# A change to a kernel

A Trainium2 kernel in raw Bass. Each change is traced through the code before it is run; then its result is given, and at the end why.

## The inputs

From the reference program:

~~~python
D_MODEL = 1024
BATCH = 1
SEQ = 256
DEPTH = 1
M_HEADS = 4
M_HEAD_DIM = 128
M_WIDTH = M_HEADS * M_HEAD_DIM
M_CHUNK = 128
CONV_WIDTH = 4
N_HEADS = 8
N_KV_GROUPS = 2
N_REP = N_HEADS // N_KV_GROUPS
N_HEAD_DIM = 64
N_WIDTH = N_HEADS * N_HEAD_DIM
N_KV_WIDTH = N_KV_GROUPS * N_HEAD_DIM
CMP_BLOCK = 32
CMP_STRIDE = 16
CMP_HIDDEN = 2 * N_HEAD_DIM
SEL_BLOCK = 64
SEL_TOPK = 16
WINDOW = 512
NSA_Q_BLOCK = 64
REL_BUCKETS = 32
REL_MAX_DIST = 1024
N_BRANCH = 2
BRANCH_WIDTH = 512
D_FF = -(-8 * D_MODEL // (3 * 256)) * 256
RMS_EPS = 1e-6
BIG = 1e9
IN_SIZES = (M_WIDTH, M_WIDTH, M_WIDTH, M_WIDTH, M_HEADS, M_HEADS,
            N_WIDTH, 6 * N_KV_WIDTH, 3 * N_HEADS, N_BRANCH * D_MODEL)
D_IN_TOTAL = sum(IN_SIZES)
MEM_LEN = 256
EPS = 1e-6
GLA_HEADS = 4
GLA_DK = D_MODEL // 8
GLA_DV = D_MODEL // 4
GLA_GATE_RANK = 16
GLA_GATE_TEMP = 16.0
GLA_CHUNK = 64
DSA_HEADS = 8
DSA_KV_HEADS = 2
DSA_HEAD_DIM = 128
IDX_HEADS = 8
IDX_DIM = 64
IDX_TOPK_MAX = 256
Q_BLOCK = 128
def setup_inputs(seed=0):
    out = dict(first_inputs(seed))
    for name, value in second_inputs(seed + 1).items():
        if name != "x":
            out[name + "_2"] = value
    return out
def setup_inputs(seed=0):
    import zlib
    import numpy as np
    out = dict(_drawn_inputs(seed))
    spreads = {}
    factors = {'g_mlstm_head': 5.229,
     'g_mem_2': 8.0,
     'b_gla_a2_2': 3.368,
     'gla_norm_2': 45.553,
     'dsa_q_norm_2': 38.992,
     'dsa_k_norm_2': 35.07,
     'idx_k_norm_2': 19.335,
     'mem_q_norm_2': 8.0,
     'mem_k_norm_2': 8.0,
     'b_r1_2': 64.0,
     'b_r2_2': 48.096,
     'g_ffn_2': 8.0}
    for name, (base, spread) in spreads.items():
        noise = np.random.default_rng([zlib.crc32(name.encode()), seed]).standard_normal(out[name].shape)
        drawn = base * np.exp(spread * noise) if base else spread * noise
        out[name] = jnp.asarray(drawn.astype(out[name].dtype))
    for name, factor in factors.items():
        out[name] = (out[name] * factor).astype(out[name].dtype)
    return out
~~~

## The kernel

This version passes the check below. Parts that the changes do not touch are left out, as marked.

~~~python
from contextlib import ExitStack
import math
import numpy as np
import concourse.bass as bass
from concourse import mybir
F32 = mybir.dt.float32
F32R = mybir.dt.float32r
ALU = mybir.AluOpType
ACT = mybir.ActivationFunctionType
AX = mybir.AxisListType
P = 128
T = 256
TT = T // P
D = 1024
KT = D // P
EPS = 1e-6
NEG = -1e30
SW = 256
RAW = 4
HI = 3
# ... lines 21 to 75 left out
    after = (i[None, :] > i[:, None]).astype(f)
# ... lines 77 to 92 left out
class Count:
    def __init__(self, sem, plan):
        self.sem, self.plan, self.n = sem, plan, 0
    def did(self, *step):
        self.n += 1
        self.plan[step] = self.n
        return self.sem, 1
    def done(self, *step):
        return self.sem, self.plan.get(step, 1)
def program(nc, dram, out, plan):
    ctx = ExitStack()
    first_ctx, second_ctx = ExitStack(), ExitStack()
    def sb(name, shape, dtype=F32, into=None):
        return (into or ctx).enter_context(nc.sbuf_tensor(name, shape, dtype))
    def sem(name):
        return ctx.enter_context(nc.semaphore(name))
    def count(name):
        return Count(sem(name), plan.setdefault(name, {}))
    def spread(ap, *dims):
        return bass.AP(tensor=ap.tensor, offset=ap.offset, ap=[list(ap.ap[0])] + [list(d) for d in dims])
    def along(ap, n):
        return spread(ap, (ap.ap[-1][0], ap.shape[-1]), (0, n))
    ident = sb("ident", [P, P])
    tri = sb("tri", [P, P])
    tri64 = sb("tri64", [P, P])
    with ExitStack() as into:
        mask_after = sb("mask_after", [P, P], into=into)
        mask_before = sb("mask_before", [P, P], into=into)
    tri_r = sb("tri_r", [P, P], F32R)
    ones_r = sb("ones_r", [P, P], F32R)
    causal = sb("causal", [P, T])
    ones = sb("ones", [P, P])
    minus_half = sb("minus_half", [P, 32])
    rows = sb("rows", [P, 2, P])
# ... lines 127 to 136 stand in the diff
    raw_ctx.close()
    w_lo = sb("w_lo", [P, RAW, KT, SW], F32R)
    w_hi = sb("w_hi", [P, HI, KT, SW], F32R)
    bank = [ctx.enter_context(nc.psum_tensor(f"bank{b}", [P, 512], F32)) for b in range(8)]
    def place(offset, name, shape, dtype=F32):
        with ExitStack() as into:
            if offset:
                sb("before_" + name, [P, offset // 4], into=into)
            return sb(name, shape, dtype, into=into)
    VECTORS = [
        [("b_qk", 8), ("b_nq", 4), ("b_merge", 16), ("b_kv", 4), ("conv", 32),
         ("g_head", 4), ("g_ffn", 8), ("pe", 32)],
        [("g_mix2", 8), ("g_mem", 8), ("g_dq", 1), ("g_dk", 1), ("g_ik", 1), ("g_mq", 2), ("g_mk", 2),
         ("g_gla", 2), ("b_gate", 24), ("g_ffn2", 8)],
    ]
    ROW = {}
    for tile, vectors in enumerate(VECTORS):
        at = 0
        for name, n in vectors:
            ROW[name] = (tile, at)
            at += n
    NROWS = [sum(n for _, n in v) for v in VECTORS]
    def col(name, i=0):
        tile, at = ROW[name]
        return cols[:, tile, at + i:at + i + 1]
    KB = 1024
    strip = place(0, "strip", [P, NH, T])
    rows_mix = place(0, "rows_mix", [KT, P])
    mixT_hi = place(64, "mixT_hi", [P, KT, T], F32R)
    w_cmp1 = place(8 * KB, "w_cmp1_sb", [P, 2, CMP_PAIRS, P])
    blk = place(24 * KB, "blk", [P, 2, CMP_PAIRS, NG, NCMP])
    cmp_in = place(24 * KB + 3840, "cmp_in", [P, 2, NG, T + 1])
# ... lines 169 to 201 left out
    sb("below_first", [P, AT // 4], into=first_ctx)
    def one(name, shape, dtype=F32):
        return sb(name, shape, dtype, into=first_ctx)
# ... lines 205 to 211 left out
    b_fg = one("b_fg", [P, MH])
    b_conv = one("b_conv", [P, 8])
    gate_in = one("gate_in", [P, TT, NSMALL])
    nsa_gate = one("nsa_gate", [P, TT, 3 * NH])
    fz = one("fz", [P, TT, MH])
    fa = one("fa", [P, TT, MH])
    fe = one("fe", [P, TT, MH])
    lf = one("lf", [P, TT, MH])
    bc = one("bc", [P, 2, TT, MH])
    cc = one("cc", [P, TT, MH])
    cm = one("cm", [P, TT, MH])
    cx = one("cx", [P, MH])
    m1 = one("m1", [P, MH])
    mm = one("mm", [P, TT, MH])
    w_st = one("w_st", [P, 3, MH])
    em = one("em", [P, TT, MH])
    den = one("den", [P, TT, MH])
    hss = one("hss", [P, TT, MH])
    hid = one("hid", [P, 2, NG * NCMP])
    kcT = one("kcT", [P, NG * NCMP])
    vc = one("vc", [NCMP, NG, ND])
    lc = one("lc", [P, TT, NH, NCMP])
    ec = one("ec", [P, TT, NH, NCMP])
    mc = one("mc", [P, TT, NH])
    sc = one("sc", [P, TT, NH])
    pcT = sig[0:NCMP, :, :].rearrange("p a b -> p (a b)").rearrange("p (t h q) -> p t h q", t=TT, h=NH)
    lg = xn[:, :, :].rearrange("p t (h k) -> p t h k", h=NREP)
    mx = one("mx", [P, 2, NREP])
    sm = one("sm", [P, 2, NREP])
    aT = qk[:, :, :].rearrange("p (b t h) (i q) -> p b t (h i) q", b=2, t=TT, i=2)
    def lg_nsa(u):
        return lg2[:, :, :] if u % 3 == 2 else lg[:, u % 3, :, :]
# ... lines 244 to 249 stand in the diff
    small2 = place(8 * KB, "small2", [P, KT, NSMALL2])
    small2_parts = place(8 * KB + 2816, "small2_parts", [P, KT, 2, NSMALL2], F32R)
    small3 = place(8 * KB, "small3", [P, KT, R_])
    APART = [0, 0, 0, 64, 64, 64, 64, 64, 256, 256, 320]
    EIGHT = [8 * KB + 8448 + 4608 + 8 * KB * i + APART[i] for i in range(11)]
    mem = place(EIGHT[0], "mem", [P, TT, D])
    mkT = place(EIGHT[0], "mkT", [P, 8, T])
    cum = place(EIGHT[0], "cum", [P, GH, T])
    ex = place(EIGHT[0] + 4 * KB, "ex", [P, GH, T])
    EXTRA = EIGHT[10] + 8 * KB
    score = place(EXTRA, "score", [P, TT, T])
    pick = place(EXTRA + 2 * KB, "pick", [P, TT, T])
    iqT = place(EIGHT[3] + 4 * KB, "iqT", [P, 4, T])
    gate_of = [gated] + [place(at, f"gate{at}", [P, 2, T]) for at in (4 * KB, 6 * KB, 8 * KB + 4352, 8 * KB + 6400)]
    dkT = place(EIGHT[0] + 4 * KB, "dkT", [P, DG, T])
    g_fin = place(EIGHT[1], "g_fin", [P, D])
    probT = place(EIGHT[1] + 4 * KB, "probT", [P, TT, 4, P])
    mergedT = place(EIGHT[1], "mergedT", [P, KT, T])
    mem_sq = place(12 * KB, "mem_sq", [P, TT, D])
    memT_hi, memT_lo = (place((36 + 8 * i) * KB, "memT_" + n, [P, KT, T], F32R) for i, n in enumerate(("hi", "lo")))
    mqT = place(EIGHT[2], "mqT", [P, 8, T])
    ki = place(EIGHT[2], "ki", [P, GH, T])
    ke_tok = place(EIGHT[2] + 4 * KB, "ke_tok", [P, TT, GH, P])
    dk = place(EIGHT[2], "dk", [P, TT, DG * DD])
    dv = place(EIGHT[2] + 2 * KB, "dv", [P, TT, DG * DD])
    gqk = place(EIGHT[3], "gqk", [P, 8, T])
    o_g_hi = place(EIGHT[3], "o_g_hi", [P, KT, T], F32R)
    mk = place(EIGHT[4], "mk", [P, TT, EH * ED])
    o_m_lo = place(EIGHT[4], "o_m_lo", [P, KT, T], F32R)
    merged_lo = place(EIGHT[4], "merged_lo", [P, KT, T], F32R)
    mv = place(EIGHT[5], "mv", [P, TT, EH * ED])
    state01 = place(EIGHT[5], "state01", [P, 2, GH, GV])
# ... lines 282 to 306 left out
    w_lo_more = [place(EIGHT[i], f"w_lo{i}", [P, KT, SW], F32R) for i in (0, 2, 8, 9)]
    w_hi_more = [place(EIGHT[i] - 64, f"w_hi{i}", [P, KT, SW], F32R) for i in (7, 10)]
# ... lines 309 to 318 left out
    onehot = xT_hi[:, 0:5, :].rearrange("p a b -> p (a b)").rearrange("p (t g s) -> p t g s", t=TT, g=NT)
    onehotT = xT_lo[:, 0, :]
# ... lines 321 to 325 left out
    sb("below_second", [P, (8 * KB + 8448) // 4], into=second_ctx)
    def two(name, shape, dtype=F32):
        return sb(name, shape, dtype, into=second_ctx)
# ... lines 329 to 335 left out
    r_one = two("r_one", [P, 2, TT, 4])
    one_g = two("one_g", [P, TT, 4], F32R)
    r_el = two("r_el", [P, TT, 4])
    r_s = two("r_s", [P, 8, TT])
    slot_key = two("slot_key", [P, TT, NT])
    weigh_r = two("weigh_r", [P, TT, 1 + PERG])
    weigh_s = two("weigh_s", [P, NT, 1 + PERG])
    weigh_u = two("weigh_u", [P, NT, PERG])
    over = two("over", [P, NGRP])
    over_g = two("over_g", [P, 1])
    over_i = two("over_i", [P, 1], mybir.dt.int32)
    row_i = two("row_i", [P, TT], mybir.dt.uint32)
    decay = two("decay", [P, GH, T // GCHUNK])
    narrow = two("narrow", [P, TT, NSMALL2])
    ik2 = two("ik2", [P, TT, 2, IDIM])
    ikT = two("ikT", [P, T])
    best = two("best", [P, TT, 8])
    smx = two("smx", [P, 2, 4])
    ssm = two("ssm", [P, 2, 4])
    second_ctx.close()
    ikw = narrow[:, :, GRANK:]
    loads = {n: sem("load_" + n) for n in ("x", "mix", "first", "ident", "const", "rows", "rows2", "broadcast", "rel", "small", "cmp", "broadcast2", "rev", "copies", "strip", "twice", "mem", "second",
                                          "narrow", "router", "g_fin", "y_rows", "y_back")}
    slab_loaded = [sem(f"slab_loaded{r}") for r in range(2 * RAW)]
    slab_used = sem("slab_used")
    w_hi_ready = sem("w_hi_ready")
    w_lo_ready = sem("w_lo_ready")
    bank_read = [sem("bank0_read"), sem("bank1_read")]
    stored = sem("stored")
    setup_pe, setup_vec, setup_act, setup_pool = (count("setup_" + e) for e in ("pe", "vec", "act", "pool"))
    norm_pe, norm_vec, norm_act, norm_pool = (count("norm_" + e) for e in ("pe", "vec", "act", "pool"))
    wide_pe = count("wide_pe")
    in1_pe, in1_vec, in1_act = (count("in1_" + e) for e in ("pe", "vec", "act"))
# ... lines 369 to 374 stand in the diff
    ff_hidden = sem("ff_hidden")
    b2_pe, b2_vec, b2_act, b2_pool = (count("second_" + e) for e in ("pe", "vec", "act", "pool"))
    moe_pe, moe_vec, moe_act, moe_pool = (count("moe_" + e) for e in ("pe", "vec", "act", "pool"))
    FILL = {0: 3, 2: 4, 4: 5, 5: 6, 6: 7}
    PC_BANK = (7, 6, 7, 3)
    STREAM = [("qk", "w_in", C_MQ, 4), ("nq", "w_in", C_NQ, 2), ("kv", "w_in", C_KV, 3),
              ("vo", "w_in", C_MV, 4), ("merge", "w_in", C_MERGE, 8),
              ("branch", "w_branch", 0, 4), ("out", "w_out", 0, 4), ("memk", "w_mem_kv_2", 0, 2),
              ("ffn", None, 0, 3 * (FF // SW) + 1), ("memk2", "w_mem_kv_2", 2 * SW, 1),
              ("memkv", "w_mem_kv_2", 4 * SW, 4), ("iq", "w_in_2", B_IQ, 2), ("mq", "w_in_2", B_MQ, 4), ("gqk", "w_in_2", B_GQ, 4),
              ("gvg", "w_in_2", B_GV, 8), ("dkv", "w_in_2", B_DKV, 2), ("dq", "w_in_2", B_DQ, 4)]
    BRANCHES = [("mem", 2, "w_o_mem_2"), ("gla", 0, "w_o_gla_2"), ("dsa", 1, "w_o_dsa_2")]
    PAIRS = [(b, j) for b in range(3) for j in range(4)]
    EARLY = 5
    def gate_slab(i):
        (name, z, _), j = BRANCHES[PAIRS[i][0]], PAIRS[i][1]
        return f"gate_{name}{j}", "w_in_2", B_GATE + z * D + j * SW, 1
    def o_slab(i):
        (name, _, w_o), j = BRANCHES[PAIRS[i][0]], PAIRS[i][1]
        return f"o_{name}{j}", w_o, j * SW, 1
    STREAM += [gate_slab(i) for i in range(EARLY)] + [o_slab(i) for i in range(EARLY)]
    for i in range(EARLY, len(PAIRS)):
        STREAM += [gate_slab(i), o_slab(i)]
    STREAM += [("out2", "w_out_2", 0, 4), ("moe", None, 0, 3 * NU)]
    SLAB, at = {}, 0
    for name, _, _, n in STREAM:
        SLAB[name] = at
        at += n
    SLABS = at
    LOADS = [2 if s in (SLAB["kv"] + 1, SLAB["kv"] + 2) else 1 for s in range(SLABS)]
    MOE = SLAB["moe"]
    MOE_ORDER = []
    for u in range(NU):
# ... lines 408 to 421 left out
    LOWS = [w_lo[:, r, :, :] for r in range(RAW)] + [v[:, :, :] for v in w_lo_more]
    HIGHS = [w_hi[:, r, :, :] for r in range(HI)] + [v[:, :, :] for v in w_hi_more]
# ... lines 424 to 459 left out
    def slab_out(eng, name, j=0):
        eng.wait_ge(slab_used, SLAB[name] + j + 1)
# ... lines 462 to 474 left out
    def high(act, end):
        for s in range(split["hi"], end):
            act.wait_ge(*loaded(s))
            if HI <= s < MOE + HI:
                act.wait_ge(slab_used, s - HI + 1)
            elif MOE + HI <= s < MOE + MORE_HI:
                act.wait_ge(*moe_pe.done("gather", KT - 1))
            elif s >= HI:
                act.wait_ge(slab_used, s - MORE_HI + 1)
            for k in halves(s):
                act.activation(HIGHS[HI_SLOT[s]][:, k, :], RAWS[SLOT[s]][:, k, :], ACT.Copy).then_inc(w_hi_ready, 1)
# ... lines 486 to 495 left out
    def split_lo(vec, name, j=0):
# ... lines 497 to 501 left out
    def second_half(pe, s):
        pe.wait_ge(w_lo_ready, parts_of(s, 1))
# ... lines 504 to 509 left out
    def w_parts(s):
        return HIGHS[HI_SLOT[s]], LOWS[SLOT[s]]
    def slab_rows(pe, s, operand, ready=None, out=None, start=0, end=KT, inside={}, columns=range(2)):
        for n in columns:
            for k in range(start, end):
                if n == 0 and k in inside:
                    inside[k]()
                if ready and n == 0:
                    ready(k)
                if n == 0 and k == max(start, KT // 2):
                    second_half(pe, s)
                ins = product(pe, out[n] if out else half(s, n),
                              [([w[:, k, n * P:(n + 1) * P] for w in w_parts(s)], [v[:, k, :] for v in operand])],
                              k == start, k == end - 1)
        return ins
    def slab_tokens(pe, s, operand, ready=None, steps=None):
        for t, k in steps or [(t, k) for t in range(TT) for k in range(KT)]:
            if ready and t == 0:
                ready(k)
            if t == 0 and k == KT // 2:
                second_half(pe, s)
            ins = product(pe, half(s, t),
                          [([v[:, k, t * P:(t + 1) * P] for v in operand], [w[:, k, :] for w in w_parts(s)])],
                          k == 0 and (t == 0 or steps is None), k == KT - 1, skip_group_check=steps is not None)
        return ins
    def slab_wide(pe, s, operand, ready=None):
        for t in range(TT):
            if t and not SECOND[s] and s in BANKED and BANKED[s] + 1 >= 2:
                pe.wait_ge(bank_read[tokens_bank(s, t)], 2 * ((BANKED[s] + 1) // 2))
            for i in range(KT // 2):
                k = i + KT // 2 * SECOND[s]
                if ready and t == 0:
                    ready(k)
                if t == 0 and i == KT // 4:
                    second_half(pe, s)
                ins = product(pe, bank[tokens_bank(s, t)][:, :],
                              [([v[:, k, t * P:(t + 1) * P] for v in operand],
                                [w.rearrange("p (k a) c -> p k (a c)", a=2)[:, i, :] for w in w_parts(s)])],
                              k == 0, k == KT - 1, skip_group_check=True)
# ... lines 549 to 551 left out
    def tile_out(eng, s, t):
        if t:
            eng.wait_ge(slab_used, s + 1)
# ... lines 555 to 557 left out
    def slabs(pe, name, kind, operand, start=0, end=4, ready=None):
        for j in range(start, end):
            slab_in(pe, SLAB[name] + j)
            kind(pe, SLAB[name] + j, operand, ready if j == start else None).then_inc(slab_used, 1)
    def narrow_parts_hi(act, name, src, parts, *ready):
        for w in ready:
            act.wait_ge(*w)
        act.activation(parts[:, :, 0, :], src[:, :, :], ACT.Copy).then_inc(*norm_act.did("narrow", name))
# ... lines 566 to 569 left out
    def narrow_product(pe, name, dst, parts, operand, n):
        pe.wait_ge(*norm_vec.done("narrow", name))
        for t in range(TT):
            for k in range(KT):
                x_hi, x_lo = (v[:, k, t * P:(t + 1) * P] for v in operand)
                pe.matmul(dst[:, t * 2 * n:(t + 1) * 2 * n], x_hi, parts[:, k, :, :], start=(k == 0), stop=False,
                          skip_group_check=True)
                ins = pe.matmul(dst[:, t * 2 * n:t * 2 * n + n], x_lo, parts[:, k, 0, :], start=False,
                                stop=(k == KT - 1), skip_group_check=True)
# ... lines 579 to 582 left out
    def norm_square(act, name, src, *ready, to=None):
        for w in ready:
# ... lines 585 to 600 left out
    def norm_scale(vec, name, src, dst=None, meanwhile=None):
# ... lines 602 to 613 left out
    def turn(pe, name, src, n, *ready):
        for w in ready:
# ... lines 616 to 621 left out
    def turned(act, name, n, dst, gain):
        for k in range(n):
            act.wait_ge(*norm_pe.done("turn", name, k | 1 if k | 1 < n else k))
            act.activation(dst[:, k, :], bank[4 + k // 2][:, (k % 2) * T:(k % 2 + 1) * T], ACT.Copy,
# ... lines 626 to 718 left out
    def attend_act(act, name, rstd, store, meanwhile):
# ... lines 720 to 734 left out
        for n, (tt, g) in enumerate(units):
# ... lines 736 to 740 left out
            for kt in range(2 if name == "mem" else tt + 1):
                act.wait_ge(*b2_pe.done("probT", name, tt, g, kt))
                act.activation((probT if name == "mem" else probT2)[:, kt, :, :],
                               turn_bank(name, n, kt)[:, :].rearrange("p (h q) -> p h q", h=4), ACT.Copy)\
# ... lines 745 to 747 left out
    def norm_turn(pe, name, *ready):
        turn(pe, name, xn, KT, norm_vec.done("scale", name, TT - 1), *ready)
    def norm_gain(act, name, gain, hi):
        act.wait_ge(*setup_vec.done("cols", ROW[gain][0]))
        turned(act, name, KT, hi, lambda k: col(gain, k))
    def norm_low(vec, name, gain, hi, lo):
        turned_lo(vec, name, KT, hi, lo, lambda k: col(gain, k))
    flat_sq = sq[:, :, :].rearrange("p a b -> p (a b)")
    def head_sums(vec, name, size, *ready):
        for w in ready:
            vec.wait_ge(*w)
        sums = s_head[name][:, :]
        vec.tensor_reduce(sums, flat_sq[:, 0:sums.shape[-1] * size].rearrange("p (n d) -> p n d", d=size), AX.X, ALU.add)\
           .then_inc(*norm_vec.did("sum", name))
        vec.wait_ge(*norm_vec.done("sum", name))
        vec.tensor_scalar(sums, sums, 1.0 / size, EPS, ALU.mult, ALU.add).then_inc(*norm_vec.did("mean", name))
    def head_scale(vec, name, src, size):
        vec.wait_ge(*norm_pool.done("root", name))
        grouped = src.rearrange("p t n -> p (t n)").rearrange("p (n d) -> p n d", d=size)
        vec.tensor_tensor(grouped, grouped, along(s_head[name][:, :], size), ALU.mult)\
           .then_inc(*norm_vec.did("scaled", name))
    def head_root(pool, name):
        sums = s_head[name][:, :]
        pool.wait_ge(*norm_vec.done("mean", name))
        pool.tensor_tensor(sums, sums, minus_half[:, 0:sums.shape[-1]], ALU.pow).then_inc(*norm_pool.did("root", name))
    UNITS = {"ffn": (FF // SW, 0)}
    def gate_at(name, e):
        return 3 * e - 1 if e else 0
    def up_at(name, e):
        return 3 * e if e else 1
    def down_at(name, e):
        n = UNITS[name][0]
        return 3 * e + 4 if e < n - 1 else 3 * n
    def units_pe(pe, name, ready, before_last=None):
        n, base = UNITS[name]
        def rows_(j, b, sem_, least, ready=None):
            s = SLAB[name] + j
# ... lines 785 to 791 stand in the diff
            if e == 0:
                evicted(pe, SLAB["memk"] + 1)
            pe.wait_ge(ff_hidden, base + e + 1)
            wh, wl = (w.rearrange("p (n a) c -> p n (a c)", n=2) for w in w_parts(s))
            second_half(pe, s)
            for b in range(4):
                t, c = b // 2, (b % 2) * 512
                ins = product(pe, bank[b][:, :],
                              [([h[:, m, t * P:(t + 1) * P] for h in (h_hi, h_lo)],
# ... lines 801 to 815 stand in the diff
        n, base = UNITS[name]
        for e in range(n):
            slab_out(act, name, gate_at(name, e))
# ... lines 819 to 826 stand in the diff
            if between is not None:
                between(e)
        split_hi(act, name, down_at(name, n - 1) - 1)
        split_hi(act, name, down_at(name, n - 1))
    def units_vec(vec, name, between=None, last=None):
# ... lines 832 to 841 stand in the diff
                slab_out(vec, name, down_at(name, e - 1))
            vec.tensor_copy(h_hi[:, :, :], gated[:, :, :]).then_inc(ff_h_hi, 1)
            vec.wait_ge(ff_h_hi, base + 1 + e)
            vec.tensor_tensor(h_lo[:, :, :], gated[:, :, :], h_hi[:, :, :].bitcast(F32), ALU.subtract)\
               .then_inc(ff_hidden, 1)
            if e:
                split_lo(vec, name, down_at(name, e - 1))
            if between is not None:
                between(e)
        split_lo(vec, name, down_at(name, n - 1) - 1)
        if last is not None:
            last()
        split_lo(vec, name, down_at(name, n - 1))
    def row_load(eng, name, src, lo=0, hi=P):
        tile, at = ROW[name]
        n = src.shape[0]
        eng.dma_start(rows[at:at + n, tile, lo:hi], src).then_inc(loads["rows2" if tile else "rows"], 16)
    def vector_rows(v):
        return v.rearrange("(n p) -> n p", p=P)
    block = ctx.enter_context(nc.Block())
    @block.sync
    def _(sp):
        sp.dma_start(x[:, :, :], dram["x"][0].rearrange("(t p) d -> p t d", p=P)).then_inc(loads["x"], 16)
        def load_slab(s, src, **dims):
            if FREED_BY[s] is not None:
                sp.wait_ge(slab_used, FREED_BY[s] + 1)
            dst = RAWS[SLOT[s]]
            if dims:
                dst = dst.rearrange("p (n a) c -> p n (a c)", **dims)
            w = SW // len(src) if isinstance(src, list) else SW
            for a, part in enumerate(src) if isinstance(src, list) else [(0, src)]:
                sp.dma_start(dst[:, :, a * w:(a + 1) * w] if w < SW else dst, part).then_inc(slab_loaded[SLOT[s]], 16)
        def load_units(name, gate, up, down):
# ... lines 875 to 878 left out
            for e in range(n):
                if e < n - 1:
                    load_slab(first + gate_at(name, e + 1), gate(e + 1))
                    load_slab(first + up_at(name, e + 1), up(e + 1))
# ... lines 883 to 912 left out
        for name, matrix, c, n in STREAM:
# ... lines 914 to 918 left out
            if name == "moe":
                for step, u in MOE_ORDER:
# ... lines 921 to 932 left out
                    sp.wait_ge(slab_used, FREED_BY[slab] + 1)
# ... lines 934 to 961 left out
    def _(pool):
# ... lines 963 to 986 left out
        pool.wait_ge(slab_used, 1)
# ... lines 988 to 990 left out
        pool.wait_ge(slab_used, SLAB["qk"] + 3)
# ... lines 992 to 1022 left out
        pool.wait_ge(slab_used, MOE_SLAB["second", NEXP - 1] + 1)
# ... lines 1024 to 1029 left out
    def _(act):
# ... lines 1031 to 1040 left out
        act.activation(HIGHS[0][:, 0:KT // 2, :], RAWS[0][:, 0:KT // 2, :], ACT.Copy).then_inc(w_hi_ready, 1)
        act.wait_ge(*norm_act.done("square", "mix", 0))
        act.wait_ge(*norm_pool.done("root", "mix"))
        for t in range(TT):
            act.activation(xn[:, t, D // 2:], x[:, t, D // 2:], ACT.Copy, scale=ss[:, 2 + t:3 + t])\
               .then_inc(*norm_act.did("scale", "mix", t))
        act.wait_ge(*setup_vec.done("cols_mix"))
        for k in range(KT):
            if k == KT // 2:
                act.wait_ge(*loaded(0))
                act.activation(HIGHS[0][:, k:, :], RAWS[0][:, k:, :], ACT.Copy).then_inc(w_hi_ready, 1)
                split["hi"] = 1
            act.wait_ge(*norm_pe.done("turn", "mix", MIX_WITH[k]))
            act.activation(xT_hi[:, k, :], mix_turned(k), ACT.Copy, scale=cols_mix[:, k:k + 1])\
               .then_inc(*norm_act.did("gain", "mix", k))
        act.wait_ge(loads["small"], 32)
        act.activation(small1_parts[:, KT, :, :], small1[:, 0:2, :], ACT.Copy).then_inc(*norm_act.did("narrow_end"))
# ... lines 1058 to 1060 left out
        act.activation(small1_rows[:, :], bank[4][0:2 * NSMALL, 0:T], ACT.Copy).then_inc(*in1_act.did("small_rows"))
# ... lines 1062 to 1065 left out
        def qk_out(j):
            slab_out(act, "qk", j)
# ... lines 1068 to 1074 left out
        def silu(n):
            act.wait_ge(*ml_vec.done("conv", n))
            act.activation(qk[:, n, :], qk[:, n, :], ACT.Silu).then_inc(*ml_act.did("silu", n))
# ... lines 1078 to 1097 left out
        slab_out(act, "kv", 0)
# ... lines 1099 to 1106 left out
        slab_out(act, "kv", 1)
# ... lines 1108 to 1134 left out
        act.activation(k_tok[:, :, :], bank[5][:, :].rearrange("p (h d) -> p h d", h=MH),
                       ACT.Copy, scale=MD ** -0.5).then_inc(*ml_act.did("k_tok"))
# ... lines 1137 to 1140 left out
        for n, b in enumerate((6, 4)):
            act.wait_ge(*ml_pe.done("c1", n))
            act.activation(c1[:, 2 * n:2 * n + 2, :], pair(b), ACT.Copy).then_inc(*ml_act.did("c1", n))
        for c, banks in enumerate(((5, 7), (6, 4))):
            for n, b in enumerate(banks):
                act.wait_ge(*ml_pe.done("num", c, n))
                act.activation(hh[:, c, 2 * n:2 * n + 2, :], pair(b), ACT.Copy).then_inc(*ml_act.did("num", c, n))
        evicted(act, SLAB["vo"] + 3)
        act.activation(sig_o[:, :, :], sig_o[:, :, :], ACT.Sigmoid).then_inc(*ml_act.did("sig_o"))
        def merge_gate(j):
            slab_out(act, "merge", j)
# ... lines 1152 to 1160 left out
        for k in range(4):
            act.wait_ge(*ml_pe.done("yT", k // 2))
            act.activation(ysT_hi[:, k, :], bank[2 + k // 2][:, (k % 2) * T:(k % 2) * T + T], ACT.Copy,
                           scale=col("g_head", k)).then_inc(*ml_act.did("yT", k))
        load(mem[:, :, :], dram["mem_2"][0].rearrange("(t p) d -> p t d", p=P), "mem")
        def compressed_turned(*which):
            for n in which:
                act.wait_ge(*ns_pe.done("pcT", n))
                act.activation(pcT[:, n // 2, (n % 2) * 4:(n % 2) * 4 + 4, :],
                               bank[PC_BANK[n]][0:NCMP, :].rearrange("p (h q) -> p h q", h=4),
                               ACT.Copy).then_inc(*ns_act.did("pcT", n))
# ... lines 1172 to 1178 left out
        def turned_p(u):
            for kt in range(u // 4 + 1):
# ... lines 1181 to 1183 left out
                act.activation(aT[:, u % 2, kt, :, :], nsa_turned(u, kt)[:, :].rearrange("p (h q) -> p h q", h=NREP),
                               ACT.Copy).then_inc(*ns_act.did("aT", u, kt))
        def nsa_high(t):
            act.wait_ge(*ns_pe.done("av", 2 * t + 1))
            act.activation(ysT_hi[:, 4:8, t * P:t * P + P], bank[2 + t][:, :].rearrange("p (h q) -> p h q", h=4),
                           ACT.Copy).then_inc(*ns_act.did("yT", t))
# ... lines 1190 to 1227 left out
        def mix_high(j):
            act.wait_ge(*mix_vec.done("mix", j))
            act.activation(mixT_hi[:, 2 * j:2 * j + 2, :].rearrange("p n t -> p (n t)"), gates_of(j, 0), ACT.Copy)\
# ... lines 1231 to 1249 left out
        norm_gain(act, "ffn", "g_ffn", xT_hi)
# ... lines 1251 to 1259 left out
        def tokens_out(name, dst, start, end, first=0):
            for j in range(start, end):
                s = SLAB[name] + j
                if SECOND[s]:
                    for t in range(TT):
                        src = tile_out(act, s, t)
                        act.activation(dst[:, t, (j - 1 - first) * SW:(j + 1 - first) * SW], src[:, :], ACT.Copy)\
# ... lines 1267 to 1278 left out
        def gqk_out(start, end):
            for j in range(start, end):
                slab_out(act, "gqk", j)
                for n in range(2):
                    act.activation(gqk[:, 2 * j + n, :], half(SLAB["gqk"] + j, n), ACT.Copy)\
                       .then_inc(*half_read(SLAB["gqk"] + j))
                split_hi(act, "gqk", j)
        def iq_out(j):
            slab_out(act, "iq", j)
            for n in range(2):
                act.activation(iqT[:, 2 * j + n, :], half(SLAB["iq"] + j, n), ACT.Copy)\
                   .then_inc(*half_read(SLAB["iq"] + j))
            split_hi(act, "iq", j)
        def branch_gate(i):
# ... lines 1293 to 1295 left out
            slab_out(act, name, 0)
# ... lines 1297 to 1309 left out
        for t in range(TT):
            src = tile_out(act, SLAB["memk2"], t)
            act.activation(mk[:, t, 2 * SW:], src[:, :], ACT.Copy).then_inc(*b2_act.did("mk2", t))
# ... lines 1313 to 1319 left out
        norm_gain(act, "mix2", "g_mix2", xT_hi)
# ... lines 1321 to 1343 left out
        def gqk_out(start, end):
            for j in range(start, end):
                slab_out(act, "gqk", j)
                for n in range(2):
                    act.activation(gqk[:, 2 * j + n, :], half(SLAB["gqk"] + j, n), ACT.Copy)\
# ... lines 1349 to 1359 left out
        def store_mem(tt, g):
            for b in range(2):
                act.activation(o_m_hi[:, 4 * b:4 * b + 4, tt * P:(tt + 1) * P],
                               bank[2 + b][:, :].rearrange("p (k q) -> p k q", k=4), ACT.Copy)\
                   .then_inc(*b2_act.did("o", "mem", tt, b))
        def gate_exponents():
            for t in range(TT):
                act.wait_ge(*b2_pe.done("cum", t))
                act.activation(cum[:, :, t * P:(t + 1) * P], bank[4 + t][:, :].rearrange("p (h q) -> p h q", h=GH),
                               ACT.Copy).then_inc(*b2_act.did("cum", t))
# ... lines 1370 to 1387 left out
        for t in range(TT):
            act.wait_ge(*b2_pe.done("ke_tok", t))
            act.activation(ke_tok[:, t, :, :], bank[4 + t][:, :].rearrange("p (h q) -> p h q", h=GH), ACT.Copy)\
# ... lines 1391 to 1393 left out
        act.activation(gg[:, :, :], gg[:, :, :], ACT.Silu).then_inc(*b2_act.did("silu"))
        def dkv_out(j):
            slab_out(act, "dkv", j)
            for t in range(TT):
                act.activation((dk, dv)[j][:, t, :], half(SLAB["dkv"] + j, t), ACT.Copy)\
# ... lines 1399 to 1422 left out
        def store_dsa(tt, g):
            act.activation(o_d_hi[:, g * DREP:(g + 1) * DREP, tt * P:(tt + 1) * P],
                           bank[2][:, :].rearrange("p (h q) -> p h q", h=4), ACT.Copy)\
# ... lines 1426 to 1431 left out
        for i in range(EARLY, len(PAIRS)):
            branch_gate(i)
            if PAIRS[i][0] == 2:
                j = PAIRS[i][1]
                act.wait_ge(*b2_vec.done("merged", "dsa", j))
                act.activation(merged_hi[:, 2 * j:2 * j + 2, :], mergedT[:, 2 * j:2 * j + 2, :], ACT.Copy)\
                   .then_inc(*b2_act.did("merged", j))
            branch_next(i)
        def raw_high(lo, hi):
            act.activation(x_hi[:, :, lo:hi], x[:, :, lo:hi], ACT.Copy).then_inc(*moe_act.did("x_hi", hi))
# ... lines 1442 to 1446 left out
        def raw_turned(j):
            act.wait_ge(*moe_pe.done("turn", j))
            for k in (2 * j, 2 * j + 1):
                act.activation(xT_raw[:, k, :], bank[4 + j][:, (k % 2) * T:(k % 2 + 1) * T], ACT.Copy,
                               scale=col("g_ffn2", k)).then_inc(*moe_act.did("xT", k))
# ... lines 1452 to 1469 left out
        for k in range(KT):
            act.wait_ge(*moe_pe.done("gather", k))
            act.activation(xgs[0][:, k, :], bank[GATHER_BANK[k]][:, :], ACT.Copy, scale=col("g_ffn2", k))\
# ... lines 1473 to 1478 left out
        def hidden_high(u):
            act.wait_ge(*moe_pe.done("turned", u))
            act.activation(turned_h[u % 2][0][:, :, :], bank[2][:, 0:T].rearrange("p (m s) -> p m s", m=2), ACT.Copy)\
               .then_inc(*moe_act.did("h_hi", u))
        def result_rows(g):
            act.wait_ge(slab_used, MOE_SLAB["down", g * PERG + PERG - 1] + 1)
            act.wait_ge(loads["y_rows"], 16 * (g + 1))
            for c in range(2):
                act.activation(y_rows[:, c * 512:(c + 1) * 512], bank[4 + 2 * (g % 2) + c][:, :], ACT.Copy)\
                   .then_inc(*moe_act.did("y_rows", g, c))
        def result_high(g):
            for c in range(2):
                act.wait_ge(*(moe_pe.done("half_down") if c == 0 else (slab_used, MOE_SLAB["down", NU - 1] + 1)))
                act.activation(slots_of(g)[0][:, 4 * c:4 * c + 4, :],
                               bank[4 + 2 * (g % 2) + c][:, :].rearrange("p (k d) -> p k d", k=4), ACT.Copy)\
                   .then_inc(*moe_act.did("y_hi", g, c))
        for u in range(NU):
# ... lines 1496 to 1499 left out
            act.wait_ge(slab_used, MOE_SLAB["second", u] + 1)
# ... lines 1501 to 1504 left out
            act.activation(silued[u % 2][:, :], bank[u % 2][:, 0:SW], ACT.Silu, scale=weigh_s[:, g, 0:1])\
# ... lines 1506 to 1511 left out
            if u == 1:
                for k in range(KT):
                    act.wait_ge(*moe_pe.done("gather_over"))
                    act.activation(xgo[0][:, k, :], bank[6 + k // 4][:, (k % 4) * P:(k % 4 + 1) * P], ACT.Copy,
                                   scale=col("g_ffn2", k)).then_inc(*moe_act.did("over", k))
            if u == 4:
                act.wait_ge(*moe_pe.done("onehotT"))
                act.activation(onehotT[:, :], bank[3][:, 0:T], ACT.Copy).then_inc(*moe_act.did("onehotT"))
# ... lines 1520 to 1522 left out
    def _(vec):
# ... lines 1524 to 1544 left out
        for k in range(KT):
# ... lines 1546 to 1548 left out
            stt_(xT_lo[:, k, :], mix_turned(k), cols_mix[:, k:k + 1], xT_hi[:, k, :].bitcast(F32), ALU.mult, ALU.subtract)\
# ... lines 1550 to 1627 left out
        for j in range(2):
            slab_out(vec, "nq", j)
# ... lines 1630 to 1647 left out
        slab_out(vec, "kv", 2)
# ... lines 1649 to 1817 left out
        def gated_branch(j, z):
            if z:
                slab_out(vec, "branch", j)
# ... lines 1821 to 1848 left out
        for j in range(4):
            slab_out(vec, "out", j)
# ... lines 1851 to 1860 left out
        norm_low(vec, "ffn", "g_ffn", xT_hi, xT_lo)
# ... lines 1862 to 1867 left out
        def after_ffn():
            slab_out(vec, "ffn", 3 * (FF // SW))
# ... lines 1870 to 1888 left out
        norm_low(vec, "mix2", "g_mix2", xT_hi, xT_lo)
# ... lines 1890 to 1994 left out
        def branch_out(i):
# ... lines 1996 to 1999 left out
            slab_out(vec, o_slab(i)[0], 0)
# ... lines 2001 to 2045 left out
        for t in range(TT):
            for h in range(GH):
                stt_(xn[:, t, h * GV:(h + 1) * GV], bank[4 + 2 * t + h // 2][:, (h % 2) * GV:(h % 2 + 1) * GV],
                     s_head["gla"][:, t * GH + h:t * GH + h + 1], gg[:, t, h * GV:(h + 1) * GV], ALU.mult, ALU.mult)\
                    .then_inc(*(b2_vec.did("gated") if t and h == GH - 1 else b2_vec.did("gated_", t, h)))
# ... lines 2051 to 2085 left out
        for j in range(4):
            s = SLAB["out2"] + j
            slab_out(vec, "out2", j)
# ... lines 2089 to 2100 left out
        for k in (KT - 2, KT - 1):
            ts_(xT_raw[:, k, :], bank[7][:, (k % 2) * T:(k % 2 + 1) * T], col("g_ffn2", k), None, ALU.mult)\
                .then_inc(*moe_vec.did("xT", k))
# ... lines 2104 to 2242 left out
    def _(pe):
# ... lines 2244 to 2257 left out
        x_parts = (xT_hi, xT_lo)
        slab_in(pe, 0)
        for k in range(KT):
            if k == KT // 2:
                second_half(pe, 0)
            pe.wait_ge(*norm_vec.done("low", "mix", k))
            for n in range(2):
                ins = product(pe, half(0, n), [([w[:, k, n * P:(n + 1) * P] for w in w_parts(0)], [v[:, k, :] for v in x_parts])],
                              k + n == 0, k == KT - 1, skip_group_check=True)
        ins.then_inc(slab_used, 1)
# ... lines 2268 to 2270 left out
        for k in range(KT):
            both = small1_parts[:, k:k + 2, :, :].rearrange("p k a n -> p (k a n)")
            for v in x_parts:
                ins = mm_(bank[4][:, 0:T], both, v[:, k, :], start=(k == 0 and v is xT_hi),
                          stop=(k == KT - 1 and v is xT_lo))
# ... lines 2276 to 2283 left out
        slabs(pe, "qk", slab_rows, x_parts, 1, 2)
        pe.wait_ge(*setup_vec.done("rev"))
        columns(1)
        slabs(pe, "qk", slab_rows, x_parts, 2, 3)
# ... lines 2288 to 2293 left out
        slabs(pe, "qk", slab_rows, x_parts, 3, 4)
# ... lines 2295 to 2300 left out
        slabs(pe, "nq", slab_rows, x_parts, 0, 2)
# ... lines 2302 to 2308 left out
        slabs(pe, "kv", slab_rows, x_parts, 0, 2)
# ... lines 2310 to 2367 left out
        slabs(pe, "merge", slab_rows, x_parts, 0, 1)
# ... lines 2369 to 2377 left out
        slabs(pe, "merge", slab_rows, x_parts, 1, 2)
# ... lines 2379 to 2425 left out
        def branch(j, z):
# ... lines 2427 to 2432 left out
            ins = slab_rows(pe, s, (ysT_hi, ysT_lo), None, [b[:, n * T:(n + 1) * T] for n in range(2)],
                            4 * z, 4 * z + 4)
            ins.then_inc(*((slab_used, 1) if z else mix_pe.did("first", j)))
        def covered_branch(n):
# ... lines 2437 to 2440 left out
            ins = slab_rows(pe, s, (ysT_hi, ysT_lo), None, [branch_bank(2, 0)[:, m * T:(m + 1) * T] for m in range(2)],
# ... lines 2442 to 2459 left out
        def cover(u):
            s = SLAB["merge"] + FILL[u]
            slab_in(pe, s)
            slab_rows(pe, s, x_parts, inside={4 if u == 2 else 7: lambda: logits(u + 1)}).then_inc(slab_used, 1)
        logits(0)
        slabs(pe, "merge", slab_rows, x_parts, 2, 3)
        logits(1)
        compressed_turn(0, 1)
        slabs(pe, "merge", slab_rows, x_parts, FILL[0], FILL[0] + 1)
# ... lines 2469 to 2496 left out
        slab_tokens(pe, SLAB["out"], (mixT_hi, mixT_lo), lambda k: pe.wait_ge(*mix_vec.done("low", k // 2)),
                    [(t, k) for t in range(TT) for k in range(6)] + [(t, k) for k in (6, 7) for t in range(TT)])\
            .then_inc(slab_used, 1)
# ... lines 2500 to 2506 left out
        def before_last():
            slab_in(pe, BEFORE_LAST)
            slab_wide(pe, BEFORE_LAST, mem_parts).then_inc(slab_used, 1)
# ... lines 2510 to 2516 left out
        slabs(pe, "iq", slab_rows, x_parts, 0, 2, parted(pe, "mix2"))
# ... lines 2518 to 2548 left out
        slabs(pe, "gqk", slab_rows, x_parts, 0, 1)
        index(1)
        slabs(pe, "gqk", slab_rows, x_parts, 1, 3)
# ... lines 2552 to 2555 left out
        slabs(pe, "gqk", slab_rows, x_parts, 3, 4)
# ... lines 2557 to 2608 left out
        for t in range(TT):
            for h in range(GH):
                dst = bank[4 + 2 * t + h // 2][:, (h % 2) * GV:(h % 2 + 1) * GV]
                mm_(dst, att[:, t, h, :], gv[:, t, h * GV:(h + 1) * GV], start=True, stop=False,
                    skip_group_check=True)
                for c in range(2):
                    n = 2 * t + c
                    if n:
                        ins = mm_(dst[c * GCHUNK:(c + 1) * GCHUNK, :], gqk[:, h, n * GCHUNK:(n + 1) * GCHUNK],
                                  state[n - 1][:, h, :], start=False, stop=(c == 1), skip_group_check=True)
# ... lines 2619 to 2621 left out
        turn(pe, "gla", xn, 8, b2_vec.done("gated"))
        slabs(pe, "dq", slab_wide, x_parts, 2, 4)
        def gate(i):
            slabs(pe, gate_slab(i)[0], slab_rows, x_parts, 0, 1)
        def branch_slab(i):
            slabs(pe, o_slab(i)[0], slab_rows, ((o_m_hi, o_m_lo), (o_g_hi, o_g_lo), (o_d_hi, o_d_lo))[PAIRS[i][0]], 0, 1)
# ... lines 2628 to 2651 left out
        for steps in (early, [(0, 6), (0, 7)] + [(1, k) for k in range(KT)]):
            for s in (SLAB["out2"], SLAB["out2"] + 1):
# ... lines 2654 to 2657 left out
                if steps is not early:
                    ins.then_inc(slab_used, 1)
# ... lines 2660 to 2667 left out
        def router(k):
            pe.wait_ge(*(moe_act.done("xT", k) if k < KT - 2 else moe_vec.done("xT", k)))
# ... lines 2670 to 2682 left out
        slab_tokens(pe, last, (merged_hi, merged_lo), None, [(1, k) for k in range(KT)]).then_inc(slab_used, 1)
# ... lines 2684 to 2693 left out
        mm_(bank[3][:, 4:8], tri_r[:, :], one1, start=True, stop=False, skip_group_check=True)
        mm_(bank[3][:, 4:8], ones_r[:, :], one0, start=False, stop=True, skip_group_check=True)
        mm_(bank[3][:, 8:12], ones_r[:, :], one0, start=True, stop=False, skip_group_check=True)
        mm_(bank[3][:, 8:12], ones_r[:, :], one1, start=False, stop=True, skip_group_check=True)\
# ... lines 2698 to 2717 left out
        for k in range(KT):
            for t in range(TT):
                ins = mm_(bank[6 + k // 4][:, (k % 4) * P:(k % 4 + 1) * P], x[:, t, k * P:(k + 1) * P],
                          onehot[:, t, NGRP, :].bitcast(F32), start=(t == 0), stop=(t == TT - 1), skip_group_check=True)
        ins.then_inc(*moe_pe.did("gather_over"))
        def tile_product(step, u):
            s = MOE_SLAB[step, u]
            slab_in(pe, s)
            w = [v.rearrange("p (k a) f -> p k (a f)", a=2) for v in w_parts(s)]
# ... lines 2727 to 2732 left out
            ins.then_inc(slab_used, 1)
# ... lines 2734 to 2739 left out
        def tile_down(u):
# ... lines 2741 to 2747 left out
            w = [v.rearrange("p (n a) c -> p n (a c)", n=2) for v in w_parts(s)]
            for c in range(2):
                ins = product(pe, bank[4 + 2 * (g % 2) + c][:, :],
                              [([v[:, m, :] for v in turned_h[u % 2]], [v[:, m, c * 512:(c + 1) * 512] for v in w])
                               for m in range(2)], e == 0, e == PERG - 1, skip_group_check=True)
                if u == NU - 1 and c == 0:
                    ins.then_inc(*moe_pe.did("half_down"))
            ins.then_inc(slab_used, 1)
# ... lines 2756 to 2764 left out
        for u in range(NU):
            pe.wait_ge(*(moe_vec.done("h", u - 2) if u >= 2 else moe_vec.done("gather", 4 if u else 3)))
            tile_product("first", u)
            if u == 0:
                pe.wait_ge(*moe_vec.done("weigh_r"))
                for g in range(NT):
                    for t in range(TT):
                        ins = mm_(bank[3][:, 16 + g * NT:16 + (g + 1) * NT], onehot[:, t, g, :].bitcast(F32),
                                  weigh_r[:, t, :], start=(t == 0), stop=(t == TT - 1), skip_group_check=True)
# ... lines 2774 to 2806 left out
~~~

## The check

Each version is built for the chip and then run in the instruction-level simulator with its race detector on. The run must end, and the outputs must be finite and agree with the reference within bounds. A version can fail by a data race, a semaphore race, a deadlock, NaN or inf, wrong values, a read of memory that it has not written, or a refusal by the build. The simulator fills memory that was never written with NaN and refuses most reads of bytes that still belong to an earlier tile. The race detector takes semaphore waits and drains, with what follows from them, as order. Queue order serves between TensorE's matmuls and transposes, except in the row-tile case below; on another engine it does not order a compute instruction's write after an earlier compute instruction's read, whatever the distance. It also counts as data races, when nothing orders them, two engines on one PSUM bank and 32-partition quadrant, reads included; two matmuls from different row tiles of one tiling mode into one bank and quadrant; and two Pool instructions in which different Q7 cores both read or both write the same 16 partitions, the cores being counted from each operand's start partition. A wait on an engine's compute instruction covers its earlier compute instructions. Most reads of SBUF or PSUM bytes last written under another tensor's name are refused, padding included.

## Change 1, to the kernel above

~~~diff
--- before.py
+++ after.py
@@ -127,10 +127,11 @@
     cols = sb("cols", [P, 2, P])
     x = sb("x", [P, TT, D])
     xn = sb("xn", [P, TT, D])
-    xT_hi = sb("xT_hi", [P, KT, T], F32R)
     with ExitStack() as into:
+        sb("above_raw", [P, KT, T], into=into)
         xT_raw = sb("xT_raw", [P, KT, T], into=into)
-    xT_lo = sb("xT_lo", [P, KT, T], F32R)
+    xT = sb("xT", [P, 2, KT, T], F32R)
+    xT_hi, xT_lo = (xT[:, a, :, :] for a in range(2))
     ss = sb("ss", [P, 8 * TT])
     raw_ctx = ExitStack()
     ring = sb("ring", [P, RAW, KT, SW], into=raw_ctx)
@@ -244,6 +245,7 @@
     first_ctx.close()
     gated = place(0, "gated", [P, 2, T])
     hT = place(2 * KB, "hT", [P, 2, T])
+    upT = place(2 * KB, "upT", [P, 2, T])
     h_hi, h_lo = (place((4 + 2 * i) * KB, "h_" + n, [P, 2, T], F32R) for i, n in enumerate(("hi", "lo")))
     NSMALL2 = GRANK + IDIM + IH
     R_ = NGRP + NEXP
@@ -369,6 +371,9 @@
     ml_pe, ml_vec, ml_act, ml_pool = (count("mlstm_" + e) for e in ("pe", "vec", "act", "pool"))
     ns_pe, ns_vec, ns_act, ns_pool = (count("nsa_" + e) for e in ("pe", "vec", "act", "pool"))
     mix_pe, mix_vec, mix_act = count("mix_pe"), count("mix_vec"), count("mix_act")
+    ff_copied = sem("ff_copied")
+    ff_gate = sem("ff_gate")
+    ff_up = sem("ff_up")
     ff_silu = sem("ff_silu")
     ff_product = sem("ff_product")
     ff_h_hi = sem("ff_h_hi")
@@ -785,7 +790,18 @@
             slab_in(pe, s)
             if least:
                 pe.wait_ge(sem_, least)
-            slab_rows(pe, s, (xT_hi, xT_lo), ready, out=[bank[b + m][:, 0:T] for m in range(2)]).then_inc(slab_used, 1)
+            w_hi, w_lo = w_parts(s)
+            for m in range(2):
+                for k in range(KT):
+                    if ready and m == 0:
+                        ready(k)
+                    if m == 0 and k == KT // 2:
+                        second_half(pe, s)
+                    pe.matmul(bank[b + m][:, :].rearrange("p (a t) -> p a t", a=2), w_hi[:, k, m * P:(m + 1) * P], xT[:, :, k, :],
+                              start=(k == 0), stop=False, skip_group_check=True)
+                    ins = pe.matmul(bank[b + m][:, 0:T], w_lo[:, k, m * P:(m + 1) * P], xT_hi[:, k, :], start=False,
+                                    stop=(k == KT - 1), skip_group_check=True)
+            ins.then_inc(slab_used, 1)
         def down(e):
             s = SLAB[name] + down_at(name, e)
             slab_in(pe, s)
@@ -801,15 +817,15 @@
                                 [w[:, m, c:c + 512] for w in (wh, wl)]) for m in range(2)], e == 0, e == n - 1,
                               skip_group_check=True)
             ins.then_inc(slab_used, 1)
-        rows_(gate_at(name, 0), 4, ff_silu, 2 * base, ready)
-        rows_(up_at(name, 0), 6, ff_product, 2 * base)
+        rows_(gate_at(name, 0), 4, ff_gate, 2 * base, ready)
+        rows_(up_at(name, 0), 6, ff_up, 2 * base)
         for e in range(n):
             if e < n - 1:
-                rows_(gate_at(name, e + 1), 4, ff_silu, 2 * (base + e + 1))
-                rows_(up_at(name, e + 1), 6, ff_product, 2 * (base + e + 1))
+                rows_(gate_at(name, e + 1), 4, ff_gate, 2 * (base + e + 1))
+                rows_(up_at(name, e + 1), 6, ff_up, 2 * (base + e + 1))
             elif before_last is not None:
-                pe.wait_ge(ff_silu, 2 * (base + n))
-                pe.wait_ge(ff_product, 2 * (base + n))
+                pe.wait_ge(ff_gate, 2 * (base + n))
+                pe.wait_ge(ff_up, 2 * (base + n))
                 before_last()
             down(e)
     def units_act(act, name, between=None):
@@ -819,8 +835,16 @@
             if base + e:
                 act.wait_ge(ff_hidden, base + e)
             for m in range(2):
-                act.activation(gated[:, m, :], bank[4 + m][:, 0:T], ACT.Silu).then_inc(ff_silu, 1)
+                act.activation(gated[:, m, :], bank[4 + m][:, T:2 * T], ACT.Copy).then_inc(ff_copied, 1)
             split_hi(act, name, gate_at(name, e))
+            for m in range(2):
+                act.wait_ge(ff_gate, 2 * (base + e) + m + 1)
+                act.activation(gated[:, m, :], gated[:, m, :], ACT.Silu).then_inc(ff_silu, 1)
+            slab_out(act, name, up_at(name, e))
+            if base + e:
+                act.wait_ge(ff_product, 2 * (base + e))
+            for m in range(2):
+                act.activation(upT[:, m, :], bank[6 + m][:, T:2 * T], ACT.Copy).then_inc(ff_copied, 1)
             split_hi(act, name, up_at(name, e))
             if e:
                 split_hi(act, name, down_at(name, e - 1))
@@ -832,10 +856,16 @@
         n, base = UNITS[name]
         for e in range(n):
             split_lo(vec, name, gate_at(name, e))
-            vec.wait_ge(ff_silu, 2 * (base + e + 1))
-            slab_out(vec, name, up_at(name, e))
             for m in range(2):
-                vec.tensor_tensor(gated[:, m, :], gated[:, m, :], bank[6 + m][:, 0:T], ALU.mult).then_inc(ff_product, 1)
+                vec.wait_ge(ff_copied, 4 * (base + e) + m + 1)
+                vec.tensor_tensor(gated[:, m, :], bank[4 + m][:, 0:T], gated[:, m, :], ALU.add).then_inc(ff_gate, 1)
+            for m in range(2):
+                vec.wait_ge(ff_copied, 4 * (base + e) + m + 3)
+                vec.tensor_tensor(upT[:, m, :], bank[6 + m][:, 0:T], upT[:, m, :], ALU.add).then_inc(ff_up, 1)
+            for m in range(2):
+                vec.wait_ge(ff_silu, 2 * (base + e) + m + 1)
+                vec.wait_ge(ff_up, 2 * (base + e) + m + 1)
+                vec.tensor_tensor(gated[:, m, :], gated[:, m, :], upT[:, m, :], ALU.mult).then_inc(ff_product, 1)
             split_lo(vec, name, up_at(name, e))
             vec.wait_ge(ff_product, 2 * (base + e + 1))
             if e:
~~~

### Trace

1. The hunks.
- Hunk 1: `xT_hi` and `xT_lo` become the two halves of one F32R tensor `xT` [P, 2, KT, T]. `xT_raw` now sits behind an 8 KiB spacer `above_raw`.
- Hunk 2: new `upT` [P, 2, T], F32, at offset 2 KiB, the same bytes as `hT`.
- Hunk 3: new semaphores `ff_copied`, `ff_gate`, `ff_up`.
- Hunk 4: `rows_` issues two matmuls per k. One writes all 512 columns of `bank[b + m]` from `xT[:, :, k, :]`, the other columns 0:256.
- Hunk 5: PE bank-reuse waits move from `ff_silu`/`ff_product` to `ff_gate`/`ff_up`.
- Hunk 6: ACT copies columns 256:512 of banks 4-5 to `gated` and of banks 6-7 to `upT`, and applies Silu in place.
- Hunk 7: DVE adds columns 0:256 into `gated` and `upT`, then multiplies. It loses `slab_out(vec, name, up_at(name, e))`.

2. Hunk 1, addresses. One [P, 8, 256] fp32 tensor is 8192 bytes per partition. Let A be the address after `xn`.
- Before: `xT_hi` at A; `xT_raw` and `xT_lo` both at A+8192.
- After: `xT` spans A to A+16384, and `xT_raw` is at A+8192. Aliasing and total space are unchanged.
- `onehot = xT_hi[:, 0:5, :]` covers 1280 contiguous elements of half 0, so the `(a b)` merge still holds.
- `onehotT = xT_lo[:, 0, :]` is written by `act.activation(onehotT[:, :], bank[3]...)` under the name `xT` before it is read.
- `xT_raw` writes never touch half 0.

3. Hunk 4, operands. `xT[:, :, k, :]` is [128, 2, 256] with steps 2048 and 1, both inside the row of 4096 elements. The output is 512 fp32, exactly one bank. Both operands are F32R. The sum formed is w_hi·x_hi + w_lo·x_hi in columns 0:256 and w_hi·x_lo in columns 256:512. Added together these give the three-term split product. The body of `product` is left out.

4. Hunk 4, written bits. At k = 0 the wide matmul has `start=True`, clears the bank's bits and writes all 512 columns. The narrow one then accumulates on 0:256, and k = 1..7 accumulate. Each m has its own bank, so no second start lands on an open group.
- `ready(k)` and `second_half` stand at the same points as in `slab_rows`, with `inside` empty.
- The Trainium skill, "PSUM — Partial Sum Buffer", states that matmuls start and complete in program order, so `slab_used` on the last one covers the slab.

5. Do columns 256:512 of banks 4-7 hold something live? `turned` reads `bank[4 + k // 2]` at both halves for the "ffn" norm. At m = 0, k = 0 only `ready(0)` has passed, while bank 4 also holds turned k = 1. The old matmul also wrote bank 4 at that point, and the detector orders by bank and quadrant. The same wait therefore had to cover every reader of that bank already. The body of `ready` is left out. Widening adds no new bank.

6. Counts, with base = 0 and n = 2816/256 = 11. ACT increments `ff_copied` in the order gate m0, gate m1, up m0, up m1, giving 4e+1 to 4e+4.
- DVE gate waits are 4e+m+1 and up waits 4e+m+3: e = 0 gives 1, 2, 3, 4; e = 5 gives 21 to 24; e = 10 gives 41 to 44.
- `ff_gate`, `ff_up`, `ff_silu` and `ff_product` each gain 2 per trip, ending at 22, which matches `2 * (base + n)`.
- Each semaphore has a single incrementing engine, so each value names one instruction.

7. Two engines on one bank? ACT reads bank 4 (m0), then bank 5 (m1). DVE reads bank 4 after `ff_copied` ≥ 4e+1 and bank 5 after 4e+2, each after ACT's read of that bank completes. DVE on bank 4 may overlap ACT on bank 5, which is a different bank. Banks 6 and 7 follow the same pattern with 4e+3 and 4e+4. Each add has one PSUM input only, as that same skill page requires of VectorE.
- PE to DVE order, now that DVE's `slab_out` is gone: ACT does `slab_out` for gate and for up before its copies, and DVE waits on those copies. The order carries through.
- PE rewrite: gate(e+1) waits `ff_gate` ≥ 2e+2 and up(e+1) waits `ff_up` ≥ 2e+2. These are the last DVE reads, which themselves follow the ACT reads.
- `before_last` waits for 22 on both semaphores.

8. `gated`.
- ACT copy(e) follows `ff_hidden` ≥ e, the last read of trip e-1.
- The DVE add follows `ff_copied`.
- Silu(m) waits `ff_gate` ≥ 2e+m+1.
- The multiply waits `ff_silu` ≥ 2e+m+1.
- The `h_hi` copy waits `ff_product` ≥ 2e+2.
Every read-after-write and write-after-read has a semaphore, including ACT against ACT through DVE.

9. `upT`. ACT writes it under its own name before DVE reads it. The multiply waits `ff_up` for the same-engine add. ACT's rewrite at trip e waits `ff_product` ≥ 2e, the previous multiplies.
- Trip 0 has no such wait. Bytes 2048 to 4096 overlap `strip`, `rows_mix` and `mixT_hi` (offset 64, 8192 bytes), the last read by PE in the "out" slabs. ACT's `slab_out` for up(0) needs `slab_used` ≥ SLAB["ffn"]+2, past all "out" slabs.
- `h_hi` begins at 4096 and `gated` ends at 2048, so they do not overlap `upT`.
- No printed line uses `hT`; uses in left-out lines cannot be seen. `between` is also left out.

10. Deadlock? Slab offsets: gate0 = 0, up0 = 1, gate1 = 2, up1 = 3, down0 = 4, gate2 = 5. The bodies of `split_hi` and `split_lo` are left out; they prepare a later slab.
- ACT order in trip e: copies, `split_hi(gate e)`, wait `ff_gate`, Silu, `slab_out(up e)`, copies, `split_hi(up e)`.
- DVE begins with `split_lo(gate e)`, which can need at most `split_hi(gate e)`. ACT issues that before its `ff_gate` wait, so the gate adds are reached.
- With HI = 3, `high` for slab s waits `slab_used` ≥ s-2. `split_hi(up e)` prepares slab up+3 and so already waited for up(e). The new `slab_out` adds nothing later than that.
- PE up(e) needs `ff_up` ≥ 2e from trip e-1 and weights split two or three calls earlier, in trip e-1 at the latest. For example, up1 (3) is split at gate0, and up2 (6) at up1.
- PE gate(e+1) needs `ff_gate` and its split. gate1 (2) comes from the calls before; gate2 (5) comes from `split_hi(gate 1)`.
- down(0), slab 4, needs `ff_hidden` ≥ 1 and `split_lo(up 0)`. DVE reaches both after up(0) without needing any later PE work. No cycle forms.

11. Three more semaphores are allocated. About 25 loads, 14 slab-related and roughly 40 counts stay below the 256 on the core, of which some are reserved.

12. Weighing. No step found a fault. The riskiest new access is ACT and DVE both reading banks 4-7. It is closed by `vec.wait_ge(ff_copied, 4 * (base + e) + m + 1)` and its `+ 3` twin, with PE reuse held by `ff_gate` and `ff_up`. Residual risk lies in unseen `between` or `hT` uses and in the builder's handling of the 3-D F32R moving operand. The forecast is a pass.

Verdict before the run: it passes the check (chance of passing: 80 in 100).

### Result

The version passed the check. It also gave the right result on a Trainium2 chip.

## Why change 1 passed

A near version read memory that it had not written, or went out of bounds:

~~~text
RuntimeError: Attempt to read data for sbuf tensor xT (id: 20) accessed memory that's potentially conflicting with
  - xT_hi (line 106, 
~~~

From that version to this one:

~~~diff
--- before.py
+++ after.py
@@ -129,9 +129,8 @@
     xn = sb("xn", [P, TT, D])
     with ExitStack() as into:
-        xT = sb("xT", [P, 2, KT, T], F32R, into=into)
-    xT_hi = sb("xT_hi", [P, KT, T], F32R)
-    with ExitStack() as into:
+        sb("above_raw", [P, KT, T], into=into)
         xT_raw = sb("xT_raw", [P, KT, T], into=into)
-    xT_lo = sb("xT_lo", [P, KT, T], F32R)
+    xT = sb("xT", [P, 2, KT, T], F32R)
+    xT_hi, xT_lo = (xT[:, a, :, :] for a in range(2))
     ss = sb("ss", [P, 8 * TT])
     raw_ctx = ExitStack()
~~~

The easiest place to break was the name under which the new wide matmul reads its moving operand. `xT[:, :, k, :]` reads both halves in one access under the name `xT`. The check's rules refuse most reads of bytes last written under another tensor's name.

In the near version `xT` was a released alias laid over separately allocated `xT_hi` and `xT_lo`. Writes such as `act.activation(xT_hi[:, k, :], ...)` and `norm_gain(act, "ffn", "g_ffn", xT_hi)` therefore landed under `xT_hi`. The message names that pair: a read of `xT` conflicting with `xT_hi`. The reading instruction is not named; it is likely the `pe.matmul` in `rows_`.

The line that keeps it right is `xT_hi, xT_lo = (xT[:, a, :, :] for a in range(2))`. Both names become views of one tensor, so the same writes now count as `xT`. In the printed lines of the kernel before the change, no access read both halves at once under a third name. The 8192-byte spacer `above_raw` keeps `xT_raw` on the bytes of the low half.

Both layouts address the same bytes, so the refusal concerns names; no chip run of the near version is shown. The shared reads of banks 4-7 are ordered by the `ff_copied` waits at 4e+m+1 and 4e+m+3.

The trace in hindsight. One detail of step 9 is false: `rows_mix` is [KT, P], 512 bytes from offset 0, so it does not overlap bytes 2048 to 4096. `strip` and `mixT_hi` do, so the conclusion of that step stands. Steps 6 and 7 decided the ordering, and their counts (44 and 22 at e = 10) hold. Step 2 recounted the addresses correctly and saw the halves as parts of `xT`. It tested the name rule only for `onehotT`, not for the new read `xT[:, :, k, :]`, where the near version failed. Steps 3, 5, 9 and 10 rested on left-out lines: `product`, `ready`, `between`, `hT`, `split_hi` and `split_lo`. Step 11's semaphore total was an estimate. The pass settles the doubts about `hT`, `between` and the 3-D F32R operand for the check, and the chip run gave the right result.

To carry over. When a change reads two adjacent SBUF tensors through one wider access pattern, check under which tensor name each byte was last written. Where a matmul reads through the wide tensor bytes that were last written under the old names, as here, the old names must be views of the wide tensor, not separate allocations under an alias.
